# A change to a kernel

A Trainium2 kernel in Tile for eight cores. Each change is traced through the code before it is run; then its result is given, and at the end why.

## The inputs

From the reference program:

~~~python
D_MODEL = 1024
BATCH = 1
SEQ = 512
DEPTH = 1
CHUNK = 64
Q_BLOCK = 128
EPS = 1e-6
MLA_HEADS = 8
MLA_NOPE = 64
MLA_ROPE = 32
MLA_V = 64
MLA_Q_RANK = 384
MLA_KV_RANK = 256
ROPE_BASE = 10000.0
MLA_WIDTH = MLA_HEADS * MLA_V
DSA_HEADS = 8
DSA_HEAD_DIM = 64
DSA_WIDTH = DSA_HEADS * DSA_HEAD_DIM
IDX_HEADS = 8
IDX_DIM = 32
TOPK_MAX = 256
REL_BUCKETS = 32
REL_MAX_DIST = 128
IN_SPLITS = (MLA_Q_RANK, MLA_KV_RANK, MLA_ROPE, MLA_WIDTH,
             DSA_WIDTH, DSA_WIDTH, DSA_WIDTH, DSA_WIDTH,
             IDX_HEADS * IDX_DIM, IDX_DIM, IDX_HEADS,
             D_MODEL, D_MODEL)
IN_TOTAL = sum(IN_SPLITS)
kernel_name = 'hybrid_mla_dsa_gated_parallel'
_drawn_inputs = setup_float32
def setup_float32(seed: int = 0) -> dict:
    key = jax.random.key(0)
    ks = jax.random.split(key, 13)
    def dense(k, shape):
        return jax.random.normal(k, shape, jnp.float32) * shape[-2] ** -0.5
    def gain(k, shape):
        return 1.0 + 0.05 * jax.random.normal(k, shape, jnp.float32)
    return {
        'x': jax.random.normal(ks[0], (BATCH, SEQ, D_MODEL), jnp.float32),
        'norm_g': gain(ks[1], (DEPTH, D_MODEL)),
        'w_in': dense(ks[2], (DEPTH, D_MODEL, IN_TOTAL)),
        'g_q_lat': gain(ks[3], (DEPTH, MLA_Q_RANK)),
        'w_uq': dense(ks[4], (DEPTH, MLA_Q_RANK, MLA_HEADS * (MLA_NOPE + MLA_ROPE))),
        'g_kv_lat': gain(ks[5], (DEPTH, MLA_KV_RANK)),
        'w_ukv': dense(ks[6], (DEPTH, MLA_KV_RANK, MLA_HEADS * (MLA_NOPE + MLA_V))),
        'w_o_a': dense(ks[7], (DEPTH, MLA_WIDTH, D_MODEL)),
        'w_o_b': dense(ks[8], (DEPTH, DSA_WIDTH, D_MODEL)),
        'w_out': dense(ks[9], (DEPTH, D_MODEL, D_MODEL)),
        'rel_bias': 0.5 * jax.random.normal(ks[10], (REL_BUCKETS, DSA_HEADS), jnp.float32),
        'final_g': gain(ks[11], (D_MODEL,)),
    }
def setup_float32(seed=0):
    import zlib
    import numpy as np
    out = dict(_drawn_inputs(seed))
    spreads = {}
    factors = {'norm_g': 4.559, 'g_q_lat': 8.0, 'g_kv_lat': 8.0, 'rel_bias': 3.131}
    for name, (base, spread) in spreads.items():
        noise = np.random.default_rng([zlib.crc32(name.encode()), seed]).standard_normal(out[name].shape)
        drawn = base * np.exp(spread * noise) if base else spread * noise
        out[name] = __import__('jax').numpy.asarray(drawn.astype(out[name].dtype))
    for name, factor in factors.items():
        out[name] = (out[name] * factor).astype(out[name].dtype)
    return out
def setup_inputs():
    return {k: jnp.asarray(v).astype(jnp.bfloat16) for k, v in setup_float32(0).items()}
~~~

## The kernel

This version passes the check below.

~~~python
import numpy as np
from concourse import mybir
import concourse.bass as bass
from concourse.libnrt import PhysicalAddress, get_dma_mask_from_physical, logical_to_physical_core_id
FP = mybir.dt.float32
BF = mybir.dt.bfloat16
FH = mybir.dt.float16
ALU = mybir.AluOpType
ACT = mybir.ActivationFunctionType
AX = mybir.AxisListType
GROUPS = [list(range(8))]
NEG = -1e30
def input_shard_spec():
    c8 = ("core_a", "core_b", "hbm")
    return {"x": (None, c8, None), "w_uq": (None, None, c8), "w_ukv": (None, None, c8)}
def _buckets(rel):
    n = np.abs(rel)
    nf = np.maximum(n, 1).astype(np.float32)
    large = 8 + (np.log(nf / np.float32(8)) / np.float32(np.log(128 / 8)) * 8).astype(np.int32)
    large = np.minimum(large, 15)
    return (rel > 0).astype(np.int32) * 16 + np.where(n < 8, n, large)
def _tables():
    import ml_dtypes
    bf = ml_dtypes.bfloat16
    rel = np.arange(1024) - 512
    onehot = np.zeros((32, 1024), np.float32)
    onehot[_buckets(rel), np.arange(1024)] = 1
    eye = np.eye(64, dtype=np.float32)
    c = np.zeros((128, 832), np.float32)
    c[:, 0:128] = np.eye(128)
    c[:, 128:192] = np.concatenate([eye, eye], 0)
    anti = eye[::-1]
    c[0:64, 192:256] = anti
    c[64:128, 256:320] = anti
    c[0:64, 320:448] = np.concatenate([eye, eye], 1)
    c[64:128, 448:576] = np.concatenate([eye, eye], 1)
    c[0:64, 576 + 64:576 + 128] = NEG
    c[:, 704:832] = 1.0
    key = np.arange(512)
    adm = np.zeros((8, 512), np.float32)
    for r in range(8):
        adm[r] = np.where(key < 64 * (r + 1), -key * 1e-35, NEG)
    half = 16
    fr = (np.float32(10000.0) ** (-np.arange(half, dtype=np.float32) / half)).astype(np.float32)
    ang = np.arange(512, dtype=np.float32)[:, None] * fr[None, :]
    cs, sn = np.cos(ang), np.sin(ang)
    kr = np.concatenate([cs, cs, -sn, sn], 1)
    sc = np.float32(96 ** -0.5)
    qr = np.concatenate([np.ones((512, 64), np.float32), cs, cs, -sn, sn], 1).T * sc
    ps = np.concatenate([np.concatenate([eye, eye], 1)] * 2, 0)
    fc = np.concatenate([np.eye(128, dtype=np.float32), ps], 1)
    return dict(onehot=onehot.astype(bf), consts=c.astype(bf), adm=adm, kr=kr.astype(np.float32),
                qr=np.ascontiguousarray(qr).astype(np.float16), fc=fc.astype(np.float32))
def kernel(tc, ins, outs):
    nc = tc.nc
    T = _tables()
    D = {k: nc.inline_tensor(v, name="tab_" + k) for k, v in T.items()}
    x, w, out = ins["x"][0], ins["w_in"][0], outs[0][0]
    from contextlib import ExitStack
    E = mybir.EngineType
    with ExitStack() as es:
        es.enter_context(tc.manual_schedule(engines={E.PE, E.Activation, E.DVE, E.SP}))
        sb = es.enter_context(tc.sbuf_pool(name="sb", bufs=1))
        pp = es.enter_context(tc.psum_pool(name="pp", bufs=4))
        dr = es.enter_context(tc.tile_pool(name="dr", bufs=1, space=bass.MemoryType.DRAM))
        def psum(shape, dt=FP, name="bank", tag="bank"):
            return pp.tile(shape, dt, name=name, tag=tag)
        def st(shape, dt=BF, name=None):
            return sb.tile(shape, dt, name=name)
        def mm(out_, lhsT, rhs, start=True, stop=True, **kw):
            nc.tensor.matmul(out_, lhsT=lhsT, rhs=rhs, start=start, stop=stop, **kw)
        def after(dma, what):
            tc.add_manual_dep(dma.ins, what.ins.name, mybir.DependencyInfo(mybir.DependencyClass.Sync, mybir.DependencyReason.DATA), reason="load order")
        def gather(dst, src, pat, kind, stream, behind=None):
            with tc.collective(replica_groups=GROUPS, shared_outs=[dst], sems=1, stream=stream) as cc:
                (recv,) = cc.sems
                inc = cc.remote_dma_broadcast_einops(dst, src, remote_sem=recv, **{kind: pat})
                trigger = cc.last_trigger
                if behind is not None:
                    after(trigger, behind)
                cc.wait_inc(recv, inc, acquire=[dst])
        xo = st([64, 1024], name="xo")
        cst = st([128, 832], name="cst")
        G = st([8, 128], name="G")
        G2 = st([5, 128], name="G2")
        wi = st([128, 8, 296], name="wi")
        idf = st([64, 64], FP, name="idf")
        psm = st([128, 128], FP, name="psm")
        wl = st([128, 8, 672], name="wl")
        adm = st([128, 256], FP, name="adm")
        oneh = st([32, 1024], name="oneh")
        rb = st([32, 8], name="rb")
        w5 = st([128, 8, 5, 64], name="w5")
        wuq = st([128, 3, 96], name="wuq")
        wukv = st([128, 2, 128], name="wukv")
        wg = st([128, 8, 256], name="wg")
        kr = st([64, 64], FP, name="kr")
        qr = st([128, 512], FH, name="qr")
        woa = st([128, 4, 1024], name="woa")
        wob = st([128, 4, 1024], name="wob")
        wo = st([128, 8, 1024], name="wo")
        fg = st([128, 512], name="fg")
        wr = w.rearrange("(k p) c -> p k c", p=128)
        nc.sync.dma_start(out=xo[:], in_=x[:, :])
        nc.scalar.dma_start(out=G[:], in_=ins["norm_g"][0].rearrange("(k p) -> k p", p=128))
        nc.sync.dma_start(out=cst[:, 0:192], in_=D["consts"][:, 0:192])
        nc.sync.dma_start(out=wi[:, 0:4, :], in_=wr[:, 0:4, 3232:3528])
        nc.sync.dma_start(out=wi[:, 4:8, :], in_=wr[:, 4:8, 3232:3528])
        nc.scalar.dma_start(out=idf[:], in_=D["fc"][0:64, 0:64])
        for c in range(0, 6, 2):
            nc.sync.dma_start(out=wl[:, c:c + 2, :], in_=wr[:, c:c + 2, 0:672])
        pid = nc.partition_id()
        for hf in range(2):
            nc.sync.dma_start(
                out=adm[hf * 64:hf * 64 + 64, :],
                in_=D["adm"][bass.ds(pid, 1), hf * 256:hf * 256 + 256].to_broadcast([64, 256]))
        nc.sync.dma_start(out=kr[:], in_=D["kr"][bass.ds(pid * 64, 64), :])
        nc.sync.dma_start(out=wl[:, 6:8, :], in_=wr[:, 6:8, 0:672])
        IDN = cst[:, 0:128]
        I2 = cst[:, 128:192]
        ANT = cst[:, 192:320]
        SEL = [cst[:, 320:448], cst[:, 448:576]]
        DM = cst[:, 576:704]
        mh = st([128, 1], FP, name="mh")
        nc.vector.memset(mh[:], -0.5)
        wm = st([128, 512], name="wm")
        nc.vector.memset(wm[:], 0.0)
        fin = [st([128, 7, 256], name=f"fin{j}") for j in range(2)]
        for j in range(2):
            nc.vector.memset(fin[j][:], 0.0)
        lm = st([128, 6, 64], FH, name="lm")
        nc.gpsimd.memset(lm[:, 5, :], 0.0)
        M = st([128, 136], FP, name="M")
        nc.gpsimd.memset(M[:, 7:8], 3e38)
        qz = st([128, 2, 8, 64], name="qz")
        nc.gpsimd.memset(qz[:], 0.0)
        def warm(n, tag="bank"):
            p = psum([128, 512], tag=tag)
            for i in range(n):
                mm(p[:], wm[:, 0:128], wm[:], i == 0, i == n - 1)
        def rsqrt(out_, ss, name):
            e = st(list(ss.shape), FP, name=name + "_e")
            nc.gpsimd.tensor_scalar(out=e[:], in0=ss, scalar1=1e-6, scalar2=None, op0=ALU.add)
            nc.gpsimd.tensor_tensor(out=out_, in0=e[:], in1=mh[0:ss.shape[0], :].to_broadcast(list(ss.shape)), op=ALU.pow)
        junk = st([128, 1024], name="junk")
        ss = st([64, 1], FP, name="ss")
        rs = st([64, 1], FP, name="rs")
        warm(6)
        px = psum([128, 8, 64], BF, tag="S")
        for k in range(8):
            nc.tensor.transpose(px[:, k, :], xo[:, k * 128:k * 128 + 128], IDN[0:64, 0:64])
        pg = psum([128, 8], BF, tag="S")
        nc.tensor.transpose(pg[:, 0:8], G[:], IDN[0:8, 0:8])
        warm(4)
        gl = st([128, 8], FP, name="gl")
        prod = st([128, 8, 64], FP, name="prod")
        HL = st([128, 8, 128], name="HL")
        nc.vector.tensor_tensor_reduce(out=junk[0:64, :], in0=xo[:], in1=xo[:], scale=1.0 / 1024, scalar=0.0, op0=ALU.mult, op1=ALU.add, accum_out=ss[:])
        nc.vector.tensor_copy(gl[:], pg[:])
        rsqrt(rs[:], ss[:], "rx")
        for j in range(2):
            c = slice(4 * j, 4 * j + 4)
            nc.vector.tensor_tensor(out=prod[:, c, :], in0=px[:, c, :], in1=gl[:, c].unsqueeze(2).to_broadcast([128, 4, 64]), op=ALU.mult)
        dgx = st([64, 64], name="dgx")
        for j in range(2):
            c = slice(4 * j, 4 * j + 4)
            nc.scalar.activation(HL[:, c, 0:64], prod[:, c, :], ACT.Copy)
            nc.vector.tensor_tensor(out=HL[:, c, 64:128], in0=prod[:, c, :], in1=HL[:, c, 0:64], op=ALU.subtract)
        nc.vector.tensor_scalar(out=dgx[:], in0=IDN[0:64, 0:64], scalar1=rs[:], scalar2=None, op0=ALU.mult)
        p1 = psum([128, 296], tag="S")
        for k in range(8):
            mm(p1[:], HL[:, k, :], wi[:, k, :], k == 0, k == 7)
        ph = psum([128, 8, 64], tag="S")
        for k in range(8):
            mm(ph[:, k, :], xo[:, k * 128:k * 128 + 128], dgx[:])
        f = st([64, 256], FP, name="f")
        lo = st([64, 256], FP, name="lo")
        fk = st([64, 40], FP, name="fk")
        lok = st([64, 40], FP, name="lok")
        nc.scalar.activation(lok[:], p1[64:128, 256:296], ACT.Copy)
        nc.scalar.activation(lo[:, 0:256], p1[64:128, 0:256], ACT.Copy)
        nc.vector.tensor_tensor(out=fk[:], in0=p1[0:64, 256:296], in1=lok[:], op=ALU.add)
        kf = st([64, 4, 32], FP, name="kf")
        nc.vector.tensor_scalar(out=kf[:], in0=fk[:, 0:32].unsqueeze(1).to_broadcast([64, 4, 32]), scalar1=rs[:], scalar2=None, op0=ALU.mult)
        la = st([64, 640], FP, name="la")
        krl = st([64, 32], FP, name="krl")
        krs = st([64, 32], FP, name="krs")
        L0 = psum([128, 384])
        L1 = psum([128, 288])
        def latent(ks):
            for k in ks:
                mm(L1[:], HL[:, k, :], wl[:, k, 384:672], k == 0, k == 7)
                mm(L0[:], HL[:, k, :], wl[:, k, 0:384], k == 0, k == 7)
        latent(range(2))
        pk = psum([128, 64], tag="S")
        mm(pk[:], kf[:].rearrange("p a b -> p (a b)"), idf[:])
        aw = st([64, 8], FP, name="aw")
        nc.vector.tensor_tensor(out=f[:, 0:256], in0=p1[0:64, 0:256], in1=lo[:, 0:256], op=ALU.add)
        nc.vector.scalar_tensor_tensor(out=aw[:], in0=fk[:, 32:40], scalar=-1.0, in1=fk[:, 32:40], op0=ALU.mult, op1=ALU.max)
        km = st([128, 64], FP, name="km")
        km_copy = nc.scalar.activation(km[:], pk[:], ACT.Copy)
        ki = st([128, 8, 64], FP, name="ki")
        gather(ki[:], km[:], "R p f -> S p R f", "repeat", "ki")
        qs = st([64, 8, 32], FP, name="qs")
        nc.vector.tensor_tensor(out=qs[:], in0=f[:, 0:256].rearrange("p (h d) -> p h d", d=32), in1=aw[:].unsqueeze(2).to_broadcast([64, 8, 32]), op=ALU.mult)
        latent(range(2, 4))
        pq = psum([128, 2, 64])
        for hh in range(2):
            mm(pq[:, hh, :], qs[:, 4 * hh:4 * hh + 4, :].rearrange("p a b -> p (a b)"), idf[:])
        hm = st([128, 8, 64], name="hm")
        nc.vector.tensor_tensor(out=hm[:], in0=ph[:], in1=gl[:, 0:8].unsqueeze(2).to_broadcast([128, 8, 64]), op=ALU.mult)
        hT = st([128, 8, 8, 64], name="hT")
        gather(hT[:], hm[:], "R p k f -> S p R k f", "repeat", "h")
        qi = st([128, 2, 64], FP, name="qi")
        nc.scalar.activation(qi[:], pq[:], ACT.Copy)
        sg = st([128, 4], FP, name="sg")
        for hh in range(2):
            nc.vector.tensor_scalar(out=sg[hh * 64:hh * 64 + 64, :], in0=fk[:, 32 + 4 * hh:36 + 4 * hh], scalar1=0.0, scalar2=0.5, op0=ALU.is_ge, op1=ALU.subtract)
        Dw = st([128, 4, 64], FP, name="Dw")
        nc.vector.tensor_tensor(out=Dw[:], in0=I2.unsqueeze(1).to_broadcast([128, 4, 64]), in1=sg[:].unsqueeze(2).to_broadcast([128, 4, 64]), op=ALU.mult)
        d_ = nc.sync.dma_start(out=rb[:], in_=ins["rel_bias"][:, :])
        after(d_, km_copy)
        nc.sync.dma_start(out=oneh[:], in_=D["onehot"][:, :])
        nc.sync.dma_start(out=G2[0:3, :], in_=ins["g_q_lat"][0].rearrange("(k p) -> k p", p=128))
        nc.sync.dma_start(out=G2[3:5, :], in_=ins["g_kv_lat"][0].rearrange("(k p) -> k p", p=128))
        nc.sync.dma_start(out=wuq[:], in_=ins["w_uq"][0].rearrange("(b p) c -> p b c", p=128))
        nc.sync.dma_start(out=wukv[:], in_=ins["w_ukv"][0].rearrange("(b p) c -> p b c", p=128))
        for k in range(0, 8):
            nc.sync.dma_start(out=w5[:, k, :, :], in_=wr[:, k, bass.ds(pid * 64 + 672, 2112)].rearrange("p (a b) -> p a b", b=64)[:, 0:33:8, :])
        nc.sync.dma_start(out=cst[:, 192:704], in_=D["consts"][:, 192:704])
        nc.sync.dma_start(out=qr[:], in_=D["qr"][:, :])
        latent(range(4, 8))
        nc.scalar.activation(la[:, 384:640], L1[64:128, 0:256], ACT.Copy)
        nc.scalar.activation(la[:, 0:384], L0[64:128, :], ACT.Copy)
        nc.scalar.activation(krl[:], L1[64:128, 256:288], ACT.Copy)
        nc.vector.tensor_tensor(out=la[:, 384:640], in0=la[:, 384:640], in1=L1[0:64, 0:256], op=ALU.add)
        nc.vector.tensor_tensor(out=la[:, 0:384], in0=la[:, 0:384], in1=L0[0:64, :], op=ALU.add)
        junk2 = st([64, 256], FP, name="junk2")
        s2 = st([64, 2], FP, name="s2")
        rs2 = st([64, 1], FP, name="rs2")
        nc.gpsimd.tensor_tensor(out=rs2[:], in0=rs[:], in1=rs[:], op=ALU.mult)
        rl = st([128, 4, 512], FP, name="rl")
        for t in range(4):
            p = psum([128, 512], tag="S")
            for hh in range(2):
                nc.tensor.matmul(p[hh * 64:hh * 64 + 64, :], lhsT=qi[32 * t:32 * t + 32, hh, :], rhs=ki[32 * t:32 * t + 32, :, :], start=True, stop=True, tile_position=(32 * t, 64 * hh))
            if t % 2 == 0:
                nc.scalar.activation(rl[:, t, :], p[:], ACT.Relu)
            else:
                nc.vector.tensor_scalar(out=rl[:, t, :], in0=p[:], scalar1=0.0, scalar2=None, op0=ALU.max)
        nc.vector.tensor_tensor(out=krs[:], in0=krl[:], in1=L1[0:64, 256:288], op=ALU.add)
        nc.scalar.activation(junk[0:64, 0:384], la[:, 0:384], ACT.Square, scale=384 ** -0.5, accum_out=s2[:, 0:1])
        nc.vector.tensor_tensor_reduce(out=junk2[:], in0=la[:, 384:640], in1=la[:, 384:640], scale=1.0 / 256, scalar=0.0, op0=ALU.mult, op1=ALU.add, accum_out=s2[:, 1:2])
        k1 = st([64, 32], FP, name="k1")
        k2 = st([64, 32], FP, name="k2")
        kp = st([64, 32], FH, name="kp")
        nc.vector.scalar_tensor_tensor(out=k1[:], in0=krs[:], scalar=rs[:], in1=kr[:, 0:32], op0=ALU.mult, op1=ALU.mult)
        nc.vector.scalar_tensor_tensor(out=k2[:, 0:16], in0=krs[:, 16:32], scalar=rs[:], in1=kr[:, 32:48], op0=ALU.mult, op1=ALU.mult)
        nc.vector.scalar_tensor_tensor(out=k2[:, 16:32], in0=krs[:, 0:16], scalar=rs[:], in1=kr[:, 48:64], op0=ALU.mult, op1=ALU.mult)
        nc.vector.tensor_tensor(out=kp[:], in0=k1[:], in1=k2[:], op=ALU.add)
        warm(1)
        p = psum([128, 256])
        for t in (0, 2, 1, 3):
            for hf in range(2):
                mm(p[hf * 64:hf * 64 + 64, :], Dw[:, t, :], rl[:, t, hf * 256:hf * 256 + 256], t == 0, t == 3)
        s0 = st([128, 256], FP, name="s0")
        nc.vector.tensor_tensor(out=s0[:], in0=p[:], in1=adm[:], op=ALU.add)
        sw = st([128, 256], FP, name="sw")
        rounds = iter(range(16))
        def topk(n, between=()):
            between = list(between)
            for _ in range(n):
                i = next(rounds)
                src = s0 if i == 0 else sw
                m8 = M[:, 8 + 8 * i:16 + 8 * i]
                nc.vector.max(out=m8, in_=src[:])
                if between:
                    between.pop(0)()
                if i < 15:
                    nc.vector.match_replace(out=sw[:], in_to_replace=m8, in_values=src[:], imm_value=-3e38)
                if between:
                    between.pop(0)()
            for b in between:
                b()
        idh = st([128, 128], FH, name="idh")
        nc.gpsimd.tensor_copy(idh[:], IDN)
        id2 = st([128, 64], FH, name="id2")
        nc.gpsimd.tensor_copy(id2[64:96, :].rearrange("p (a b) -> p a b", a=2), IDN[64:96, 64:96].unsqueeze(1).to_broadcast([32, 2, 32]))
        d2 = st([64, 2, 64], FP, name="d2")
        e2 = st([64, 2], FP, name="e2")
        r2 = st([64, 2], FP, name="r2")
        nc.gpsimd.tensor_scalar(out=e2[:], in0=s2[:], scalar1=rs2[:], scalar2=1e-6, op0=ALU.mult, op1=ALU.add)
        nc.gpsimd.tensor_tensor(out=r2[:], in0=e2[:], in1=mh[0:64, :].to_broadcast([64, 2]), op=ALU.pow)
        nc.gpsimd.tensor_tensor(out=r2[:], in0=r2[:], in1=rs[:].to_broadcast([64, 2]), op=ALU.mult)
        mk_d2 = lambda: nc.vector.tensor_tensor(out=d2[:], in0=IDN[0:64, 0:64].unsqueeze(1).to_broadcast([64, 2, 64]), in1=r2[:].unsqueeze(2).to_broadcast([64, 2, 64]), op=ALU.mult)
        topk(1, [mk_d2])
        pg2 = psum([128, 5], BF)
        nc.tensor.transpose(pg2[:], G2[:], IDN[0:5, 0:5])
        gl2 = st([128, 5], FP, name="gl2")
        nc.scalar.activation(gl2[:], pg2[:], ACT.Copy)
        rv = st([8, 1024], name="rv")
        for j in range(2):
            p = psum([8, 512])
            mm(p[:], rb[:], oneh[:, j * 512:j * 512 + 512])
            nc.scalar.activation(rv[:, j * 512:j * 512 + 512], p[:], ACT.Copy)
        rd = dr.tile([8, 1024], BF, name="rd")
        nc.sync.dma_start(out=rd[:], in_=rv[:])
        kvm = st([128, 512], name="kvm")
        qm = st([128, 8, 64], name="qm")
        pqk = psum([128, 512], name="pqk")
        def qk(ks):
            for k in ks:
                mm(pqk[:], w5[:, k, 1:3, :].rearrange("p a b -> p (a b)"), hT[:, :, k, :], k == 0, k == 7)
        qk(range(2))
        p = psum([128, 6, 64], FP)
        for b in range(5):
            mm(p[:, b, :], la[:, b * 128:b * 128 + 128], d2[:, b // 3, :])
        mm(p[64:96, 5, :], kp[:], idh[0:64, 0:64])
        nc.scalar.activation(lm[:, 0:5, :], p[:, 0:5, :], ACT.Copy)
        lm_copy = nc.scalar.activation(lm[64:96, 5, :], p[64:96, 5, :], ACT.Copy)
        for k in range(0, 8, 4):
            d_ = nc.sync.dma_start(out=wg[:, k:k + 4, :], in_=wr[:, k:k + 4, bass.ds(pid * 256 + 3528, 256)])
            if k == 0:
                after(d_, lm_copy)
        lt = st([128, 8, 6, 64], FH, name="lt")
        gather(lt[:], lm[:], "R p b f -> S p R b f", "repeat", "lat")
        qk(range(2, 8))
        for hf in range(2):
            r = slice(hf * 64, hf * 64 + 64)
            nc.scalar.activation(kvm[r, 0:256], pqk[64:128, hf * 256:hf * 256 + 256], ACT.Copy)
        p = psum([128, 4, 64])
        for r in range(8):
            o = (r % 2) * 64
            for k in range(8):
                mm(p[o:o + 64, r // 2, :], hT[:, r, k, :], w5[:, k, 3, :], k == 0, k == 7)
        kv_copy = nc.scalar.activation(kvm[:, 256:512], p[:].rearrange("p a b -> p (a b)"), ACT.Copy)
        kva = st([128, 8, 512], name="kva")
        gather(kva[:], kvm[:], "R p f -> S p R f", "repeat", "kv")
        for hf in range(2):
            r = slice(hf * 64, hf * 64 + 64)
            nc.scalar.activation(qm[r, :, :].rearrange("p a b -> p (a b)"), pqk[0:64, :], ACT.Copy, scale=0.125)
        qa = st([128, 8, 64], name="qa")
        gather(qa[:], qm[:], "R p S f -> S p R f", "rearrange", "q")
        for hf in range(2):
            r = slice(hf * 64, hf * 64 + 64)
            nc.gpsimd.tensor_copy(qz[r, hf, :, :], qa[r, :, :])
        B = st([128, 4, 512], name="B")
        for hh in range(2):
            v = rd[hh:hh + 1, bass.ds(449 - 64 * pid, 575)]
            src = bass.AP(tensor=v.tensor, offset=v.offset, ap=[[1, 64], [2048, 4], [1, 512]])
            d_ = nc.sync.dma_start(out=B[hh * 64:hh * 64 + 64, :, :], in_=src)
            if hh == 0:
                after(d_, kv_copy)
        woar = ins["w_o_a"][0].rearrange("(t p) c -> p t c", p=128)
        wobr = ins["w_o_b"][0].rearrange("(t p) c -> p t c", p=128)
        wor = ins["w_out"][0].rearrange("(k p) c -> p k c", p=128)
        nc.sync.dma_start(out=woa[:, 0:2, :], in_=woar[:, 0:2, :])
        nc.sync.dma_start(out=woa[:, 2:4, :], in_=woar[:, 2:4, :])
        nc.sync.dma_start(out=wob[:, 0:2, :], in_=wobr[:, 0:2, :])
        uq = st([128, 3, 128], FH, name="uq")
        ukv = st([128, 2, 128], FH, name="ukv")
        for b in range(2):
            nc.gpsimd.tensor_scalar(out=ukv[:, b, :], in0=wukv[:, b, :], scalar1=gl2[:, 3 + b:4 + b], scalar2=None, op0=ALU.mult)
        for b in range(3):
            nc.gpsimd.tensor_scalar(out=uq[:, b, 0:96], in0=wuq[:, b, :], scalar1=gl2[:, b:1 + b], scalar2=None, op0=ALU.mult)
        nc.gpsimd.tensor_copy(uq[:, :, 96:112], uq[:, :, 80:96])
        nc.gpsimd.tensor_copy(uq[:, :, 112:128], uq[:, :, 64:80])
        th = st([128, 512], FP, name="th")
        zc = st([128, 512], FP, name="zc")
        zap = st([64, 512], FP, name="zap")
        zb = st([64, 8, 64], name="zb")
        zg = st([128, 8, 2, 64], name="zg")
        v3 = lambda a: a.rearrange("p (r f) -> p r f", f=64)
        pz = psum([128, 512], name="pz")
        def zmm(ks):
            for k in ks:
                for o in range(2):
                    mm(pz[o * 64:o * 64 + 64, :], w5[:, k, 4 * o, :], hT[:, :, k, :], k == 0, k == 7)
        zmm(range(4))
        qT = st([128, 512], FH, name="qT")
        kT = st([128, 512], FH, name="kT")
        pk_ = psum([128, 512])
        mm(pk_[64:128, :], id2[64:96, :], lt[64:96, :, 5, :], True, True, tile_position=(64, 64))
        for b in range(2):
            mm(pk_[0:64, :], ukv[:, b, 0:64], lt[:, :, 3 + b, :], b == 0, b == 1)
        pq_ = psum([128, 512])
        for b in range(3):
            mm(pq_[:], uq[:, b, :], lt[:, :, b, :], b == 0, b == 2)
        nc.scalar.activation(kT[:], pk_[:], ACT.Copy)
        topk(8)
        nc.vector.tensor_tensor(out=qT[:], in0=pq_[:], in1=qr[:], op=ALU.mult)
        zmm(range(4, 8))
        va = st([128, 4, 64], name="va")
        pva = psum([128, 4, 64], name="pva")
        for kb in range(4):
            for i in range(2):
                for b in range(2):
                    mm(pva[i * 64:i * 64 + 64, kb, :], lt[:, 2 * kb + i, 3 + b, :], ukv[:, b, 64:128], b == 0, b == 1)
        def gate_mm(i):
            p = psum([128, 8, 64])
            for k in range(8):
                mm(p[:].rearrange("p a b -> p (a b)"), wg[:, k, i * 128:i * 128 + 128], hT[:, :, k, :], k == 0, k == 7)
            return p
        def gate_act(i, p):
            return nc.scalar.activation(zg[:, :, i, :], p[:], ACT.Tanh, scale=0.5)
        nm = st([128, 4], FP, name="nm")
        sm = st([128, 4], FP, name="sm")
        ri = st([128, 4], FP, name="ri")
        PTm = [st([128, 4, 128], name=f"PTm{qb}") for qb in range(4)]
        dgm = st([128, 4, 128], name="dgm")
        Pm = [st([128, 512], name=f"P{qb}") for qb in range(4)]
        sp = []
        for qb in range(4):
            n = 128 * (qb + 1)
            p = psum([128, 512], tag="S")
            sp.append(p)
            mm(p[:, 0:n], qT[:, qb * 128:qb * 128 + 128], kT[:, 0:n], True, False)
            mm(p[:, qb * 128:n], IDN, DM, False, True)
        pg0 = gate_mm(0)
        def mla_max(qb):
            n = 128 * (qb + 1)
            nc.vector.tensor_reduce(out=nm[:, qb:qb + 1], in_=sp[qb][:, 0:n], axis=AX.X, op=ALU.max, negate=True)
            nc.scalar.activation(Pm[qb][:, 0:n], sp[qb][:, 0:n], ACT.Exp, bias=nm[:, qb:qb + 1], accum_out=sm[:, qb:qb + 1])
        def mla_rec(qb):
            nc.vector.reciprocal(ri[:, qb:qb + 1], sm[:, qb:qb + 1])
        def mla_dg(qb):
            nc.vector.tensor_scalar(out=dgm[:, qb, :], in0=IDN, scalar1=ri[:, qb:qb + 1], scalar2=None, op0=ALU.mult)
        pT = [None] * 4
        def mla_T(qb):
            pT[qb] = psum([128, 4, 128], name=f"pT{qb}")
            for kb in range(qb + 1):
                mm(pT[qb][:, kb, :], Pm[qb][:, kb * 128:kb * 128 + 128], dgm[:, qb, :])
        def mla_TC(qb):
            return nc.scalar.activation(PTm[qb][:, 0:qb + 1, :], pT[qb][:, 0:qb + 1, :], ACT.Copy)
        def mla_pv(qb):
            for kb in range(qb + 1):
                mm(py[0:64, qb * 128:qb * 128 + 128], va[:, kb, :], PTm[qb][:, kb, :], kb == 0, kb == qb)
        pS = [None] * 4
        def dsa_logits(t):
            pS[t] = psum([128, 512], name=f"pS{t}", tag="S")
            mm(pS[t][:], ANT, B[:, t, :], True, False)
            for kh in range(2):
                for hh in range(2):
                    mm(pS[t][hh * 64:hh * 64 + 64, kh * 256:kh * 256 + 256], qz[:, kh, 2 * t + hh, :], kva[:, 2 * t + hh, 0:256], False, False)
        topk(1, [lambda: mla_max(0), lambda: mla_max(1)])
        nc.scalar.activation(va[:], pva[:], ACT.Copy)
        nc.scalar.activation(th[:], pz[:], ACT.Tanh, scale=0.5)
        nc.scalar.activation(zc[:], pz[:], ACT.Copy, scale=0.25)
        topk(1, [lambda: (mla_rec(0), mla_max(2)), lambda: mla_dg(0)])
        mla_T(0)
        mla_TC(0)
        dsa_logits(0)
        topk(1, [lambda: (mla_rec(1), mla_max(3)), lambda: mla_dg(1)])
        mla_T(1)
        gate_act(0, pg0)
        mla_TC(1)
        dsa_logits(1)
        nc.scalar.activation(th[:], th[:], ACT.Copy, bias=1.0)
        nc.gpsimd.tensor_tensor(out=zap[:], in0=th[0:64, :], in1=zc[0:64, :], op=ALU.mult)
        nc.gpsimd.tensor_tensor(out=zb[:], in0=v3(th[64:128, :]), in1=v3(zc[64:128, :]), op=ALU.mult)
        topk(1, [lambda: mla_rec(2), lambda: mla_dg(2)])
        mla_T(2)
        mla_TC(2)
        py = psum([128, 512], name="py")
        mla_pv(0)
        mla_pv(1)
        dsa_logits(2)
        topk(1, [lambda: mla_rec(3), lambda: mla_dg(3)])
        mla_T(3)
        mla_TC(3)
        mla_pv(2)
        dsa_logits(3)
        mla_pv(3)
        zbr = st([64, 8, 64], name="zbr")
        gather(zbr[:], zb[:], "R p S f -> S p R f", "rearrange", "zb")
        zz = st([128, 4, 64], FP, name="zz")
        zv = zbr[:].rearrange("p (t h) f -> p t h f", h=2)
        for h in range(2):
            nc.gpsimd.tensor_copy(zz[h * 64:h * 64 + 64, :, :], zv[:, :, h, :])
        d_ = nc.sync.dma_start(out=wob[:, 2:4, :], in_=wobr[:, 2:4, :])
        topk(2)
        C = st([128, 129], FP, name="C")
        for hf in range(2):
            nc.vector.tensor_scalar(out=C[hf * 64:hf * 64 + 64, :], in0=M[64 - hf * 64:128 - hf * 64, 7:136], scalar1=-5e29, scalar2=None, op0=ALU.max)
        mn = st([128, 129], FP, name="mn")
        nc.vector.tensor_tensor(out=mn[:], in0=M[:, 7:136], in1=C[:, ::-1], op=ALU.min)
        thr = st([128, 1], FP, name="thr")
        nc.vector.tensor_reduce(out=thr[:], in_=mn[:], axis=AX.X, op=ALU.max)
        ma = st([128, 256], name="ma")
        nc.vector.tensor_scalar(out=ma[:], in0=s0[:], scalar1=thr[:], scalar2=NEG, op0=ALU.is_lt, op1=ALU.mult)
        ya = st([64, 8, 64], name="ya")
        ya_op = nc.vector.tensor_tensor(out=ya[:].rearrange("p a b -> p (a b)"), in0=py[0:64, :], in1=zap[:], op=ALU.mult)
        yr = st([64, 8, 64], name="yr")
        gather(yr[:], ya[:], "R p S f -> S p R f", "rearrange", "ya")
        y2 = st([128, 4, 64], name="y2")
        yrv = yr[:].rearrange("p (t h) f -> p t h f", h=2)
        for h in range(2):
            y2_op = nc.gpsimd.tensor_copy(y2[h * 64:h * 64 + 64, :, :], yrv[:, :, h, :])
        for t in range(4):
            for hf in range(2):
                mm(pS[t][:, hf * 256:hf * 256 + 256], SEL[hf], ma[:], False, hf == 1)
        pg1 = gate_mm(1)
        TA = st([128, 4, 2, 64], name="TA")
        def a_half(pA, j):
            for cb in range(4 * j, 4 * j + 4):
                for t in range(4):
                    mm(pA[:, cb, :], woa[:, t, cb * 128:cb * 128 + 128], y2[:, t, :], t == 0, t == 3)
        def a_gate(pA):
            nc.vector.scalar_tensor_tensor(out=TA[:], in0=zr[:, 0:4, :, :], scalar=1.0, in1=pA[:].rearrange("p (a b) f -> p a b f", b=2), op0=ALU.add, op1=ALU.mult)
        def a_out(po, cbs):
            for cb in cbs:
                for hf in range(2):
                    mm(po[hf * 64:hf * 64 + 64, :], TA[:, cb // 2, cb % 2, :], wo[:, cb, hf * 512:hf * 512 + 512], False, False)
        nb = st([128, 4], FP, name="nb")
        sb_ = st([128, 4], FP, name="sb_")
        rb_ = st([128, 4], FP, name="rb_")
        y3 = st([128, 4, 64], name="y3")
        dgb = st([128, 4, 128], name="dgb")
        Pb = [st([128, 512], name=f"Pb{t}") for t in range(4)]
        PTb = [st([128, 4, 128], name=f"PTb{t}") for t in range(4)]
        pv = psum([128, 4, 64], name="pv")
        def smax(t):
            nc.vector.tensor_reduce(out=nb[:, t:t + 1], in_=pS[t][:], axis=AX.X, op=ALU.max, negate=True)
            nc.scalar.activation(Pb[t][:], pS[t][:], ACT.Exp, bias=nb[:, t:t + 1], accum_out=sb_[:, t:t + 1])
        def norm(t):
            p = psum([128, 4, 128])
            for kb in range(4):
                mm(p[:, kb, :], Pb[t][:, kb * 128:kb * 128 + 128], dgb[:, t, :])
            return p
        def pvs(t, p):
            if t == 0:
                nc.vector.tensor_copy(PTb[t][:], p[:])
            else:
                nc.scalar.activation(PTb[t][:], p[:], ACT.Copy)
            for kb in range(4):
                for hh in range(2):
                    r = slice(hh * 64, hh * 64 + 64)
                    mm(pv[r, t, :], kva[:, 2 * t + hh, 256 + kb * 64:320 + kb * 64], PTb[t][:, kb, hh * 64:hh * 64 + 64], kb == 0, kb == 3)
        def gated(t):
            nc.vector.tensor_tensor(out=y3[:, t, :], in0=pv[:, t, :], in1=zz[:, t, :], op=ALU.mult)
        def b_side(t):
            for cb in range(8):
                mm(pB[:, cb, :], wob[:, t, cb * 128:cb * 128 + 128], y3[:, t, :], t == 0 and cb == 0, t == 3 and cb == 7)
        pA = psum([128, 8, 64], name="pA")
        def dg(t):
            nc.vector.reciprocal(rb_[:, t:t + 1], sb_[:, t:t + 1])
            nc.vector.tensor_scalar(out=dgb[:, t, :], in0=IDN, scalar1=rb_[:, t:t + 1], scalar2=None, op0=ALU.mult)
        pA = psum([128, 8, 64], name="pA")
        for t in range(4):
            smax(t)
        last_g = gate_act(1, pg1)
        zr = st([128, 8, 2, 64], name="zr")
        gather(zr[:], zg[:], "R p S a f -> S p R a f", "rearrange", "zg", y2_op)
        for c in range(0, 8, 2):
            d_ = nc.sync.dma_start(out=wo[:, c:c + 2, :], in_=wor[:, c:c + 2, :])
            if c == 0:
                after(d_, ya_op)
            if c == 4:
                after(d_, last_g)
        for hf in range(2):
            nc.sync.dma_start(out=fg[hf * 64:hf * 64 + 64, :], in_=ins["final_g"][hf * 512:hf * 512 + 512].unsqueeze(0).to_broadcast([64, 512]))
        nc.sync.dma_start(out=psm[:], in_=D["fc"][:, 128:256])
        dg(0)
        n0 = norm(0)
        dg(1)
        n1 = norm(1)
        a_half(pA, 0)
        dg(2)
        n2 = norm(2)
        pvs(0, n0)
        pvs(1, n1)
        dg(3)
        n3 = norm(3)
        a_half(pA, 1)
        pvs(2, n2)
        gated(0)
        gated(1)
        po = psum([128, 512], tag="S", name="po")
        for hf in range(2):
            mm(po[hf * 64:hf * 64 + 64, :], IDN[0:64, 0:64], xo[:, hf * 512:hf * 512 + 512], True, False, tile_position=(0, hf * 64))
        pB = psum([128, 8, 64], tag="S", name="pB")
        b_side(0)
        pvs(3, n3)
        b_side(1)
        gated(2)
        gated(3)
        a_gate(pA)
        b_side(2)
        b_side(3)
        a_out(po, range(2))
        mg = st([128, 8, 64], name="mg")
        tav = TA[:].rearrange("p a b f -> p (a b) f")
        def merge(j):
            c = slice(4 * j, 4 * j + 4)
            nc.vector.scalar_tensor_tensor(out=mg[:, c, :].rearrange("p (a b) f -> p a b f", b=2), in0=zr[:, 4 + 2 * j:6 + 2 * j, :, :], scalar=1.0, in1=pB[:, c, :].rearrange("p (a b) f -> p a b f", b=2), op0=ALU.add, op1=ALU.mult)
            c = slice(2 if j == 0 else 4, 4 * j + 4)
            nc.vector.tensor_tensor(out=mg[:, c, :], in0=mg[:, c, :], in1=tav[:, c, :], op=ALU.add)
        merge(0)
        merge(1)
        for cb in range(8):
            for hf in range(2):
                mm(po[hf * 64:hf * 64 + 64, :], mg[:, cb, :], wo[:, cb, hf * 512:hf * 512 + 512], False, cb == 7)
        sf = st([128, 1], FP, name="sf")
        nc.scalar.activation(junk[:, 0:512], po[:], ACT.Square, scale=1.0 / 32, accum_out=sf[:])
        p = psum([128, 1], tag="S")
        mm(p[:], psm[:], sf[:])
        ef = st([128, 1], FP, name="ef")
        nc.vector.tensor_scalar(out=ef[:], in0=p[:], scalar1=1e-6, scalar2=None, op0=ALU.add)
        rf = st([128, 1], FP, name="rf")
        nc.gpsimd.tensor_tensor(out=rf[:], in0=ef[:], in1=mh[:], op=ALU.pow)
        of = [st([128, 256], name=f"of{j}") for j in range(2)]
        for j in range(2):
            c = slice(256 * j, 256 * j + 256)
            nc.vector.scalar_tensor_tensor(out=of[j][:], in0=po[:, c], scalar=rf[:], in1=fg[:, c], op0=ALU.mult, op1=ALU.mult)
        with tc.collective(replica_groups=GROUPS, shared_outs=[fin[0][:], fin[1][:]], sems=2, stream="fin") as cc:
            for arm in tc.SwitchCoreId([E.Pool]):
                rank = arm.logical % 8
                chip = arm.logical - rank
                phys = [logical_to_physical_core_id(chip + r, arm.node_id_4, trn_type="TRN2") for r in range(8)]
                masks = [get_dma_mask_from_physical(q, phys[0]) for q in phys]
                to = PhysicalAddress.from_phys(phys[0], node_id=arm.node_id_4)
                if rank == 0:
                    cc.wait_entry_barrier(synchronizes=[fin[0][:], fin[1][:]])
                    for j in range(2):
                        cc.wait_inc(cc.sems[j], sum(bin(m).count("1") for m in masks[1:]), acquire=[fin[j][:]])
                else:
                    for j in range(2):
                        cc.remote_dma(fin[j][:, rank - 1, :], of[j][:], remote_sem=cc.sems[j], pid=to.pnc, routing_id=to.rid, dma_engine_mask=masks[rank])
        ov = out.rearrange("(r p) (n f) -> n p r f", r=8, n=2)
        for j in range(2):
            nc.scalar.dma_start(out=ov[:, :, 0, 256 * j:256 * j + 256], in_=of[j][:])
        for j in range(2):
            for hf in range(2):
                eng = nc.sync if hf == 0 else nc.scalar
                eng.dma_start(out=ov[hf, :, 1:8, 256 * j:256 * j + 256], in_=fin[j][hf * 64:hf * 64 + 64, :, :])
~~~

## The check

Each version is built for the chip and then run in the instruction-level simulator with its race detector on. The run must end, and the outputs must be finite and agree with the reference within bounds. A version can fail by a data race, a semaphore race, a deadlock, NaN or inf, wrong values, a read of memory that it has not written, or a refusal by the build. The simulator fills memory that was never written with NaN and refuses most reads of bytes that still belong to an earlier tile. Tile gives a tile its slot at its first write; tiles of one tag take their slots in the order in which the code first writes them, while other ready work may be reordered; a deadlock over slots is found when the kernel is built.

## Change 1, to the kernel above

~~~diff
--- before.py
+++ after.py
@@ -39,7 +39,7 @@
     key = np.arange(512)
     adm = np.zeros((8, 512), np.float32)
     for r in range(8):
-        adm[r] = np.where(key < 64 * (r + 1), -key * 1e-35, NEG)
+        adm[r] = np.where(key < 64 * (r + 1), -key * 1e-35, NEG).reshape(256, 2).T.reshape(-1)
     half = 16
     fr = (np.float32(10000.0) ** (-np.arange(half, dtype=np.float32) / half)).astype(np.float32)
     ang = np.arange(512, dtype=np.float32)[:, None] * fr[None, :]
@@ -227,7 +227,7 @@
         nc.sync.dma_start(out=wukv[:], in_=ins["w_ukv"][0].rearrange("(b p) c -> p b c", p=128))
         for k in range(0, 8):
             nc.sync.dma_start(out=w5[:, k, :, :], in_=wr[:, k, bass.ds(pid * 64 + 672, 2112)].rearrange("p (a b) -> p a b", b=64)[:, 0:33:8, :])
-        nc.sync.dma_start(out=cst[:, 192:704], in_=D["consts"][:, 192:704])
+        nc.sync.dma_start(out=cst[:, 192:832], in_=D["consts"][:, 192:832])
         nc.sync.dma_start(out=qr[:], in_=D["qr"][:, :])
         latent(range(4, 8))
         nc.scalar.activation(la[:, 384:640], L1[64:128, 0:256], ACT.Copy)
@@ -262,7 +262,7 @@
         p = psum([128, 256])
         for t in (0, 2, 1, 3):
             for hf in range(2):
-                mm(p[hf * 64:hf * 64 + 64, :], Dw[:, t, :], rl[:, t, hf * 256:hf * 256 + 256], t == 0, t == 3)
+                mm(p[hf * 64:hf * 64 + 64, :], Dw[:, t, :], rl[:, t, hf::2], t == 0, t == 3)
         s0 = st([128, 256], FP, name="s0")
         nc.vector.tensor_tensor(out=s0[:], in0=p[:], in1=adm[:], op=ALU.add)
         sw = st([128, 256], FP, name="sw")
@@ -272,11 +272,13 @@
             for _ in range(n):
                 i = next(rounds)
                 src = s0 if i == 0 else sw
+                if i == 11:
+                    nc.vector.match_replace(out=sw[:], in_to_replace=M[:, 88:96], in_values=sw[:], imm_value=-3e38)
                 m8 = M[:, 8 + 8 * i:16 + 8 * i]
                 nc.vector.max(out=m8, in_=src[:])
                 if between:
                     between.pop(0)()
-                if i < 15:
+                if i != 10 and i < 15:
                     nc.vector.match_replace(out=sw[:], in_to_replace=m8, in_values=src[:], imm_value=-3e38)
                 if between:
                     between.pop(0)()
@@ -450,7 +452,9 @@
         mla_T(0)
         mla_TC(0)
         dsa_logits(0)
-        topk(1, [lambda: (mla_rec(1), mla_max(3)), lambda: mla_dg(1)])
+        mla_rec(1)
+        mla_max(3)
+        mla_dg(1)
         mla_T(1)
         gate_act(0, pg0)
         mla_TC(1)
@@ -458,14 +462,16 @@
         nc.scalar.activation(th[:], th[:], ACT.Copy, bias=1.0)
         nc.gpsimd.tensor_tensor(out=zap[:], in0=th[0:64, :], in1=zc[0:64, :], op=ALU.mult)
         nc.gpsimd.tensor_tensor(out=zb[:], in0=v3(th[64:128, :]), in1=v3(zc[64:128, :]), op=ALU.mult)
-        topk(1, [lambda: mla_rec(2), lambda: mla_dg(2)])
+        mla_rec(2)
+        mla_dg(2)
         mla_T(2)
         mla_TC(2)
         py = psum([128, 512], name="py")
         mla_pv(0)
         mla_pv(1)
         dsa_logits(2)
-        topk(1, [lambda: mla_rec(3), lambda: mla_dg(3)])
+        mla_rec(3)
+        mla_dg(3)
         mla_T(3)
         mla_TC(3)
         mla_pv(2)
@@ -478,15 +484,27 @@
         for h in range(2):
             nc.gpsimd.tensor_copy(zz[h * 64:h * 64 + 64, :, :], zv[:, :, h, :])
         d_ = nc.sync.dma_start(out=wob[:, 2:4, :], in_=wobr[:, 2:4, :])
-        topk(2)
         C = st([128, 129], FP, name="C")
-        for hf in range(2):
-            nc.vector.tensor_scalar(out=C[hf * 64:hf * 64 + 64, :], in0=M[64 - hf * 64:128 - hf * 64, 7:136], scalar1=-5e29, scalar2=None, op0=ALU.max)
         mn = st([128, 129], FP, name="mn")
-        nc.vector.tensor_tensor(out=mn[:], in0=M[:, 7:136], in1=C[:, ::-1], op=ALU.min)
         thr = st([128, 1], FP, name="thr")
-        nc.vector.tensor_reduce(out=thr[:], in_=mn[:], axis=AX.X, op=ALU.max)
+        bad = st([128, 1], name="bad")
+        nbad = st([1, 1], mybir.dt.int32, name="nbad")
         ma = st([128, 256], name="ma")
+        def threshold(a, b):
+            for hf in range(2):
+                nc.vector.tensor_scalar(out=C[hf * 64:hf * 64 + 64, a:b], in0=M[64 - hf * 64:128 - hf * 64, 7 + a:7 + b], scalar1=-5e29, scalar2=None, op0=ALU.max)
+            lo_, hi_ = 128 - (b - 1), 128 - a
+            nc.vector.scalar_tensor_tensor(out=mn[:, a:b], in0=M[:, 7 + lo_:8 + hi_], scalar=-5e29, in1=C[:, a:b][:, ::-1], op0=ALU.max, op1=ALU.min)
+            nc.vector.tensor_reduce(out=thr[:], in_=mn[:, a:b], axis=AX.X, op=ALU.max)
+        threshold(40, 89)
+        nc.vector.tensor_tensor(out=bad[:], in0=M[:, 95:96], in1=thr[:], op=ALU.is_gt)
+        pbad = psum([1, 1])
+        mm(pbad[:], bad[:], cst[:, 704:705])
+        nc.vector.tensor_copy(nbad[:], pbad[:])
+        more = nc.values_load(nbad[:], engines=[E.DVE], min_val=0, max_val=128)
+        with tc.If(more > 0):
+            topk(5)
+            threshold(0, 129)
         nc.vector.tensor_scalar(out=ma[:], in0=s0[:], scalar1=thr[:], scalar2=NEG, op0=ALU.is_lt, op1=ALU.mult)
         ya = st([64, 8, 64], name="ya")
         ya_op = nc.vector.tensor_tensor(out=ya[:].rearrange("p a b -> p (a b)"), in0=py[0:64, :], in1=zap[:], op=ALU.mult)
@@ -498,7 +516,7 @@
             y2_op = nc.gpsimd.tensor_copy(y2[h * 64:h * 64 + 64, :, :], yrv[:, :, h, :])
         for t in range(4):
             for hf in range(2):
-                mm(pS[t][:, hf * 256:hf * 256 + 256], SEL[hf], ma[:], False, hf == 1)
+                mm(pS[t][:, hf::2], SEL[hf], ma[:], False, hf == 1)
         pg1 = gate_mm(1)
         TA = st([128, 4, 2, 64], name="TA")
         def a_half(pA, j):
~~~

### Trace

1. The diff, hunk by hunk.
 - `adm` rows are permuted by `.reshape(256, 2).T.reshape(-1)`; shape (512,) is unchanged.
 - The `cst` load grows from columns 192:704 to 192:832.
 - The index-score matmul takes `rl[:, t, hf::2]`; its output is the same `p` bank.
 - `topk` skips the `match_replace` of round 10 and runs it at the head of round 11.
 - Three `topk(1, ...)` calls become bare `mla_rec`/`mla_max`/`mla_dg` calls.
 - `topk(2)` and the full merge are replaced by `threshold(40, 89)`, tiles `bad` and `nbad`, a "bank" tile `pbad`, a `values_load` on DVE, and `tc.If(more > 0)` around `topk(5)` and `threshold(0, 129)`.
 - The mask matmul writes `pS[t][:, hf::2]`.

2. Is the key permutation the same in all three places? `reshape(256, 2).T` puts keys 0, 2, ..., 510 first and then 1, 3, ..., 511. The unchanged `adm` DMA gives half `hf` columns `hf*256:hf*256+256`, so column j of half hf is key 2j+hf. `rl[:, t, hf::2]` has 256 elements, the last at 510 or 511, and column j is again key 2j+hf. `ma` inherits this from `s0`, and `SEL[hf]` sends column j of half hf to `pS[t][:, hf::2]` position j, key 2j+hf. All three agree.

3. Is the strided PSUM output legal, and does it accumulate? Each instruction covers 256 fp32 columns within one 2 KiB bank. The Trainium skill's PSUM page says that a strided output sets bits only on the columns it addresses, and that a matmul without the first flag adds where the bit is set. `mm(pS[t][:], ANT, B[:, t, :], True, False)` has set all 512 columns on all 128 partitions, so both strided writes add. For this fp32 matmul output, non-contiguous access costs speed only. The moving operand `rl[:, t, hf::2]` reads SBUF at an 8-byte step, element-aligned.

4. Rounds: `topk(1, [mk_d2])` is round 0, `topk(8)` rounds 1 to 8, the next two `topk(1)` rounds 9 and 10. That is 11 rounds, ranks 1 to 88, in M columns 8 to 95. `topk(5)` takes 11 to 15. At i = 11, `in_to_replace=M[:, 88:96]` is exactly what round 10 wrote, since 8+80 = 88. Thus the deferred replace completes before the max of round 11, and round 15 ends at M column 135. The iterator is consumed at build time, so no round is repeated.

5. First merge, a=40, b=89. C columns 40 to 88 are written from M columns 47 to 95, both halves. `lo_` = 40 and `hi_` = 88, so in0 is `M[:, 47:96]`, 49 columns; `C[:, 40:89]` reversed is 49 columns, ranks 88 down to 40. First pair 40+88, middle 64+64, last 88+40: each sums to 128, as in the old full merge. All M columns read are written by rounds 4 to 10. For (0, 129), `lo_` = 0, `hi_` = 128, in0 is `M[:, 7:136]`; column 7 is the earlier Pool memset of 3e38, and the rest come from 16 rounds.

6. Does the added clamp on in0 change the threshold? Old mins could be -1e30, yet the pair at rank 0 was at least -5e29. Now every min is at least -5e29. On core 0 each half has 32 admissible keys, ranks 40 and beyond are NEG, and the threshold is -5e29: all admissible keys stay. On core 1 each half has 64; the pair 64+64 gives the smallest admissible value. Same answers.

7. Does the partial range miss cases without the flag? Suppose the true split needs at least 89 from one half. Then that half's rank 88 is at least the true threshold T, while the other half's rank 40 is at most T, so the estimate is at most T. If strictly below T, `M[:, 95:96]` is greater than `thr` and the flag rises. If equal to T, the estimate is right. Both halves are tested, since `bad` spans 128 partitions. A NEG rank 88 does not exceed -5e29, so short rows raise no flag.

8. The counter. `bad` is bf16 with 0 or 1, contracted over 128 partitions with `cst[:, 704:705]`. Is that column written? `c[:, 704:832] = 1.0`, and the DMA now reaches 832, the tile's full width. The result is at most 128, exact in fp32; DVE copies it from PSUM as the one PSUM input and casts it to int32 in SBUF. `min_val=0, max_val=128` cover it.

9. Slots of "bank", bufs 4. Near the change the first writes are pg0, pT0, pT1, pT2, py, pT3, pbad, pg1, n0, n1, pA, n2, pv, n3. In turn: py follows pg0, freed by `gate_act(0)`; pT3 follows pT0; pbad follows pT1, freed by `mla_TC(1)`; pg1 follows pT2; n0 follows py, freed by `ya_op`; n1 follows pT3; pA follows pbad, freed by the `nbad` copy. Then n2 follows pg1, freed by `gate_act(1)`; pv follows n0, freed by the copy in `pvs(0)` before its matmuls; n3 follows n1, freed by `pvs(1)`. Does `ya_op` depend on n0? It needs `py` and `zap` only, after the branch on DVE. No cycle follows.

10. Removed rounds: their interleaved calls remain, in the old order. `mla_rec(1)` needs the Exp issued in round 9, `mla_rec(2)` the one in round 10, `mla_rec(3)` the Exp of the moved `mla_max(3)`; each is earlier on ACT. The "S" tiles pS0 to pS3 take the banks of sp0 to sp3 after those Exps. `dsa_logits(1)` follows `mla_max(3)` as before.

11. The branch. Inside it are only DVE instructions on `s0`, `sw`, `M`, `C`, `mn`, `thr`, with `more` loaded on DVE. If it is not taken, M columns 96 to 135 and C columns outside 40:89 stay unwritten; is anything reading them? Only `threshold(0, 129)` does, in the branch. `thr` is written on both paths before `ma`. PE and ACT take `ma`, after the branch. Tile generates the semaphores, including across `tc.If`; how counts are evened on the untaken path is not printed, nor the body of `values_load`. `SwitchCoreId([E.Pool])` shows single-engine branching under the same manual schedule.

12. Operands: `scalar_tensor_tensor` has both SBUF inputs starting at partition 0, so the two-quadrant hang of the Vector page does not apply. The half-swapping `tensor_scalar` has one tensor input. The new SBUF tiles are at most a few bytes per partition, and `pbad` takes a slot of the existing "bank" tag, so space is not in question.

13. No fault follows from the printed lines. The riskiest new access is the conditional rewrite of `thr` and the unwritten tail of `M`; the first `threshold(40, 89)` closes it by writing `thr` on every path and reading only columns 47 to 95. What remains is how the builder treats a DVE-only `If` in a manual schedule. The forecast is a pass.

Verdict before the run: it passes the check (chance of passing: 75 in 100).

### Result

The version passed the check.

## Why change 1 passed

A near version deadlocked:

~~~text
concourse.bass_interp.DeadlockException: Deadlock detected!
Tile bank_702 (needed by I-703, InstMatmult from kernel.py::71) is waiting for a slot of tag 'S' of pool 'pp' (bufs=4); all of that tag's slots are held by pS0_619, pS1_634, pS2_654, pS3_671.
If the tiles on a line above must be live at the same time, raise bufs= for their tag or give some of them another tag.
Core 0, ins I-704, InstTensorCopy from kernel.py::503 deadlocked waiting for instruction I-703, InstMatmult from kernel.py::71 to complete in instruction I-704
Core 0, ins I-706, InstTensorLoad from kernel.py::504 deadlocked waiting for instruction I-704, InstTensorCopy from kernel.py::503 to complete in instruction I-706
[cut]
~~~

From that version to this one:

~~~diff
--- before.py
+++ after.py
@@ -499,5 +499,5 @@
         threshold(40, 89)
         nc.vector.tensor_tensor(out=bad[:], in0=M[:, 95:96], in1=thr[:], op=ALU.is_gt)
-        pbad = psum([1, 1], tag="S")
+        pbad = psum([1, 1])
         mm(pbad[:], bad[:], cst[:, 704:705])
         nc.vector.tensor_copy(nbad[:], pbad[:])
~~~

The change could most easily have broken at the slot of the count tile. The near version's `pbad = psum([1, 1], tag="S")` asks for a fifth live tile of a tag with bufs=4. Its message says that the four slots are held by pS0_619, pS1_634, pS2_654 and pS3_671, that I-703 (InstMatmult) waits for one, that the InstTensorCopy I-704 waits for I-703, and that the InstTensorLoad I-706 waits for I-704.

The code completes the cycle. The `pS` tiles stay live until `smax` has read them. `smax` follows the mask matmuls on `ma`, `ma` needs `thr`, which `tc.If(more > 0)` may rewrite, and `more` is loaded from `nbad`, copied from `pbad`. No `pS` slot can be freed before `pbad` has one.

In this version `pbad = psum([1, 1])` uses the default tag "bank". Of that tag's tiles, those written earlier, `py` apart, are read by instructions that need neither `more` nor `ma`. `mla_TC` empties the `pT` tiles, `gate_act(0, pg0)` empties `pg0`, and only `py` waits for `ya_op`, which the code places after the branch on DVE.

The deciding rule, from the message and the code: a tile's slot must not wait on tiles whose release depends on that tile. By the check's own text, a deadlock over slots is found when the kernel is built.

On a chip. No chip run of this version is shown, and a pass in the simulator leaves that open.

The trace in hindsight. Step 9 decided it: it lists `pbad` among the "bank" tiles and finds a slot freed by `mla_TC(1)`, with no cycle. Its exact successor pairs assume rotation of slots, a guess; the conclusion does not need it, since of the earlier tiles only `py` stays live past `pbad`. It never says what the four "S" tiles would do to `pbad`.

Step 11 has three false statements. One is "PE and ACT take `ma`". `ma` is read only by the matmuls with `SEL[hf]`, so by PE; ACT reads `pS`. Another lists `s0` among the operands inside the branch: rounds 11 to 15 take `src = sw`, and `threshold` does not touch `s0`. The third says that only `threshold(0, 129)` reads the columns left unwritten on the other path: the `match_replace` calls of rounds 11 to 14 also read M columns 96 to 127, in the branch after each `max` has written them, so the conclusion holds. The precedent of `SwitchCoreId([E.Pool])` is weak, since Pool is not among the engines given to `manual_schedule`.

Steps 11 and 13 left open the DVE-only `If` and `values_load`, whose bodies are not printed. The pass settles that they build and run in the simulator; whether the branch was taken is not shown.

To carry over. When a change adds a PSUM tile whose result decides a branch or threshold, check that a slot of its tag can be freed without that result, and choose the tag accordingly.
